# A change to a kernel

A Trainium2 kernel in raw Bass. Each change is traced through the code before it is run; then its result is given, and at the end why.

## The inputs

From the reference program:

~~~python
D_MODEL = 1024
BATCH = 1
SEQ = 128
DEPTH = 2
DEC_BATCH = 1
DEC_SEQ = 128
PAST_LEN = 128
GRID_W = 64
BLOCK = 128
WINDOW = 128
ROPE_BASE = 10000.0
A_HEADS = 8
A_KV_HEADS = 2
A_GROUP = A_HEADS // A_KV_HEADS
A_HEAD_DIM = 64
A_SCALE = A_HEAD_DIM ** -0.5
MLA_HEADS = 8
MLA_Q_RANK = 256
MLA_KV_RANK = 128
MLA_NOPE_DIM = 64
MLA_ROPE_DIM = 32
MLA_V_DIM = 64
MLA_SCALE = (MLA_NOPE_DIM + MLA_ROPE_DIM) ** -0.5
A_Q_W = A_HEADS * A_HEAD_DIM
A_KV_W = A_KV_HEADS * A_HEAD_DIM
AB_SPLITS = (A_Q_W, A_Q_W + A_KV_W, A_Q_W + 2 * A_KV_W,
             A_Q_W + 2 * A_KV_W + MLA_Q_RANK,
             A_Q_W + 2 * A_KV_W + MLA_Q_RANK + MLA_KV_RANK)
AB_IN_W = A_Q_W + 2 * A_KV_W + MLA_Q_RANK + MLA_KV_RANK + MLA_ROPE_DIM
AB_OUT_W = A_Q_W + MLA_HEADS * MLA_V_DIM
S5_WIDTH = D_MODEL
S5_GROUP_CH = 16
S5_GROUPS = S5_WIDTH // S5_GROUP_CH
S5_STATE = 64
N_EXPERTS = 64
TOP_K = 6
EXPERT_FF = 128
SHARED_FF = 128
ROUTED_SCALE = 2.5
N_EVEN = (DEPTH + 1) // 2
LN_EPS = 1e-5
~~~

The reference program's inputs, by name, type and shape:

~~~text
x_prompt: float32 [1, 128, 1024]
x_sample: float32 [1, 128, 1024]
c: float32 [1, 1024]
cache_attn_k: float32 [1, 1, 128, 2, 64]
cache_attn_v: float32 [1, 1, 128, 2, 64]
cache_mla_ckv: float32 [1, 1, 128, 128]
cache_mla_krope: float32 [1, 1, 128, 32]
state_ssm: float32 [1, 1, 2, 2, 64, 64]
c_ctx: float32 [1024]
ada_w: float32 [2, 1024, 6144]
ada_b: float32 [2, 6144]
ln_mix_g: float32 [2, 1024]
ln_mix_b: float32 [2, 1024]
ln_ffn_g: float32 [2, 1024]
ln_ffn_b: float32 [2, 1024]
w_in_ab: float32 [1, 1024, 1184]
attn_sink: float32 [1, 8]
mla_q_norm: float32 [1, 256]
mla_kv_norm: float32 [1, 128]
mla_w_uq: float32 [1, 256, 768]
mla_w_ukv: float32 [1, 128, 1024]
w_out_ab: float32 [1, 1024, 1024]
w_in_c: float32 [1, 1024, 1024]
s5_lam_re: float32 [1, 2, 64, 64]
s5_lam_im: float32 [1, 2, 64, 64]
s5_log_dt: float32 [1, 2, 64]
s5_b_re: float32 [1, 2, 64, 64, 16]
s5_b_im: float32 [1, 2, 64, 64, 16]
s5_c_re: float32 [1, 2, 64, 16, 64]
s5_c_im: float32 [1, 2, 64, 16, 64]
s5_d: float32 [1, 1024]
w_out_c: float32 [1, 1024, 2048]
router_w: float32 [2, 1024, 64]
router_bias: float32 [2, 64]
exp_w_gate: float32 [2, 64, 1024, 128]
exp_w_up: float32 [2, 64, 1024, 128]
exp_w_down: float32 [2, 64, 128, 1024]
sh_w_gate: float32 [2, 1024, 128]
sh_w_up: float32 [2, 1024, 128]
sh_w_down: float32 [2, 128, 1024]
~~~

## The kernel

This version passes the check below. Parts that the changes do not touch are left out, as marked.

~~~python
import math
from contextlib import ExitStack
import numpy as np
import concourse.bass as bass
from concourse import mybir
F32 = mybir.dt.float32
F32R = mybir.dt.float32r
U32 = mybir.dt.uint32
ALU = mybir.AluOpType
ACT = mybir.ActivationFunctionType
AX_X = mybir.AxisListType.X
P = 128
D = 1024
KD = D // P
TOK = 128
REQ = 2
# ... lines 17 to 29 left out
NE, TOPK, FF = 64, 6, 128
# ... lines 31 to 34 left out
SLOT = 3 * KD * FF
SIDE = 8
GRID_W, ROPE_BASE = 64, 10000.0
G5, C5, P5 = 64, 16, 64
CH = 8
NC5 = TOK // CH
CC = CH * C5
RJ = REQ * NC5
NAT = G5 // 4
PFW = 140
def wait(eng, sem, value):
    if not isinstance(value, int) or value > 0:
        eng.wait_ge(sem, value)
# ... lines 48 to 94 left out
def build(nc, t, outs):
# ... lines 96 to 98 left out
    with top:
# ... lines 100 to 102 left out
        def sem(name):
            layer_sems.append(nc.alloc_semaphore(name=name))
            return layer_sems[-1]
        def lasting_sem(name):
            return nc.alloc_semaphore(name=name)
        PS = top.enter_context(nc.psum_tensor("PS", [P, 8, 512], F32))
# ... lines 109 to 114 left out
        raw = [sb(f"raw{i}", [P, SLOT]) for i in range(RING)]
# ... lines 116 to 120 left out
        et_d = nc.dram_tensor("s5_into_state", [P, NAT, 1024], F32, kind="Internal").ap()
        f_d = nc.dram_tensor("s5_from_state", [P, NAT, 1024], F32, kind="Internal").ap()
        kt_d = nc.dram_tensor("s5_inside_taps", [C5, 4, 15, NAT * C5], F32, kind="Internal").ap()
# ... lines 124 to 172 left out
        def part_gate(sp, w, landed, tile=None):
# ... lines 174 to 176 left out
        class Modulate:
            def __init__(self, name, s, scope, columns_ready=None, channel=lambda k: slice(k, D, KD), hl=None):
                self.s = s
                self.HT = sb(name + "_HT", [P, KD, REQ * TOK], F32, scope)
                hl = sb(name + "_HThl", [P, 2, KD, REQ * TOK], F32R, scope) if hl is None else hl
# ... lines 182 to 188 stand in the diff
                for r in range(REQ):
                    for half in range(2):
                        for i in range(4):
                            k = half * 4 + i
                            mm = pe.transpose(PS[:, 2 * r + half, i * P:(i + 1) * P], X[:, r, self.channel(k)], ident)
# ... lines 194 to 215 stand in the diff
            pe.matmul(out, ah, bh, start=start, stop=False, skip_group_check=True)
            pe.matmul(out, ah, bl, start=False, stop=False, skip_group_check=True)
            return pe.matmul(out, al, bh, start=False, stop=stop, skip_group_check=True)
        class Norm:
            def __init__(self, name, l, ffn, banks, out_ready, scope, g_ap, b_ap, tmp=None, gb=None, gate=None):
# ... lines 221 to 238 left out
            def vector(self, dve):
                def gated(r):
                    self.out_ready(dve, r)
                    for n in range(2):
                        at = slice(n * 512, n * 512 + 512)
# ... lines 244 to 270 left out
            def scalar(self, act):
                act.wait_ge(s_eps, 1)
                act_step(act, act.activation(self.rs[:, 0, 3:4], eps[:, 0:1], ACT.Sqrt))
                for r in range(REQ):
                    act.wait_ge(self.var, r + 1)
                    act.activation(self.rs[:, r, 0:1], self.mv[:, r, 1:2], ACT.Sqrt, bias=eps[:, 0:1]).then_inc(self.std, 1)
                    if r == 0:
                        act.wait_ge(self.coef, 1)
                        act.activation(self.tmp[:, r, :], self.tmp[:, r, :], ACT.Identity, bias=self.rs[:, r, 2:3],
                                       scale=self.rs[:, r, 1:2]).then_inc(self.unit, 1)
# ... lines 281 to 287 left out
        class Project:
            def __init__(self, name, w, width, count, bank, lh, ll, scope, evac):
                self.name, self.width, self.count, self.bank, self.lh, self.ll, self.evac = name, width, count, bank, lh, ll, evac
                self.view = w.rearrange("(p k) n -> p k n", k=KD)
                self.wh = [sb(f"{name}_wh{i}", [P, KD, width], F32R, scope) for i in range(2)]
                self.wl = [sb(f"{name}_wl{i}", [P, KD, width], F32R, scope) for i in range(2)]
                self.landed = [sem(f"{name}_landed{i}") for i in range(RING)]
                self.hi, self.lo = sem(name + "_high"), sem(name + "_low")
                self.mm = sem(name + "_multiplied")
                self.ready = [sem(f"{name}_out{r}") for r in range(REQ)]
            def raw(self, b):
                return raw[b % RING][:, 0:KD * self.width].rearrange("p (k n) -> p k n", k=KD)
# ... lines 300 to 305 stand in the diff
                for b in range(RING, self.count):
                    sp.wait_ge(self.lo, b - RING + 1)
                    self.load(sp, b)
# ... lines 309 to 316 stand in the diff
            def scalar(self, act, first=0):
                for b in range(first, self.count + 1):
                    if b < self.count:
                        self.high(act, b)
                        self.act_between(act, b)
                    if b and self.evac:
                        act.wait_ge(self.mm, 2 * b - 1)
                        self.evac(act, b - 1, 0).then_inc(self.ready[0], 1)
            def vector(self, dve, first=0):
                for b in range(first, self.count + 1):
                    if b < self.count:
                        self.low(dve, b)
                        self.dve_between(dve, b)
                    if b and self.evac:
                        dve.wait_ge(self.mm, 2 * b)
                        self.evac(dve, b - 1, 1).then_inc(self.ready[1], 1)
# ... lines 333 to 341 stand in the diff
                                self.pe_half(pe, b, r)
                            mm = three(pe, out, self.lh[:, k, at], self.ll[:, k, at], self.wh[b % 2][:, k, :], self.wl[b % 2][:, k, :],
                                       start=(n == 0), stop=(n == KD - 1))
                        mm.then_inc(self.mm, 1)
        class Turn:
            def __init__(self, name, src, oh, ol):
                self.src, self.oh, self.ol = src, oh, ol
                self.turned, self.hi, self.lo = sem(name + "_turned"), sem(name + "_high"), sem(name + "_low")
# ... lines 350 to 356 left out
            def scalar(self, act):
                for q in range(4):
                    act.wait_ge(self.turned, q + 1)
                    act.activation(self.oh[:, q % 2 * 4:q % 2 * 4 + 4, q // 2 * TOK:q // 2 * TOK + TOK],
                                   PS[:, q, :].rearrange("p (k t) -> p k t", k=4), ACT.Copy).then_inc(self.hi, 1)
            def vector(self, dve):
                for q in range(4):
                    dve.wait_ge(self.hi, q + 1)
                    at = (slice(None), slice(q % 2 * 4, q % 2 * 4 + 4), slice(q // 2 * TOK, q // 2 * TOK + TOK))
                    dve.tensor_tensor(self.ol[at], PS[:, q, :].rearrange("p (k t) -> p k t", k=4), self.oh[at].bitcast(F32),
                                      ALU.subtract).then_inc(self.lo, 1)
        class Attend:
            def __init__(self, name, QT, KT, V, dim, scale, sink, merged, at, bufs):
                self.n, self.QT, self.KT, self.V, self.dim, self.scale, self.sink, self.merged, self.at = \
                    name, QT, KT, V, dim, scale, sink, merged, at
                self.Pb, self.PT = bufs
                self.st = sb(name + "_softmax", [P, 8, REQ, H], F32, mix_scope[0])
                self.scores, self.maxed = sem(name + "_scores"), sem(name + "_negmax")
                self.probs, self.tot, self.es = sem(name + "_probs"), sem(name + "_rowsums"), sem(name + "_sink_exp")
                self.pturn, self.pt = sem(name + "_probs_turned"), [sem(f"{name}_probsT{i}") for i in range(2)]
                self.pv, self.done = sem(name + "_values"), sem(name + "_merged")
# ... lines 378 to 446 left out
            def scalar(self, act):
                st = self.st
                for r in range(REQ):
                    act.wait_ge(self.maxed, r + 1)
                    for h in range(H):
                        w = TOK * (1 + r)
                        base = h * TOK if r == 0 else H * TOK + 2 * h * TOK
                        act.activation(self.Pb[:, base:base + w], self.sbank(r)[:, h, :], ACT.Exp, bias=st[:, 1, r, h:h + 1],
                                       scale=self.scale, accum_out=st[:, 4, r, h:h + 1]).then_inc(self.probs, 1)
                    if self.sink is not None:
                        act.activation(st[:, 5, r, :], st[:, 3, r, :], ACT.Exp).then_inc(self.es, 1)
                for c in (0, 2, 4):
                    act.wait_ge(self.pturn, c + 1)
                    bank = [6, 7, 0, 1, 2, 3][c]
                    act.activation(self.PT[:, 4 * c * P:4 * (c + 1) * P], PS[:, bank, :], ACT.Copy).then_inc(self.pt[0], 1)
# ... lines 462 to 495 left out
            def scalar(self, act):
                S = self.S
                act.wait_ge(self.landed, 32)
                act.activation(S(0), self.par[:, 2, :], ACT.Exp).then_inc(self.waves, 1)
                act.wait_ge(self.made, 1)
                act.activation(S(5), S(3), ACT.Exp).then_inc(self.waves, 1)
                act.activation(S(6), S(3), ACT.Exp, scale=-1.0).then_inc(self.waves, 1)
                act.wait_ge(self.made, 2)
                act.activation(S(7), S(10), ACT.Sin).then_inc(self.waves, 1)
                act.activation(S(8), S(14), ACT.Sin).then_inc(self.waves, 1)
# ... lines 506 to 654 left out
        def mixer0(project_in, project_out_holder):
# ... lines 656 to 659 left out
            with ExitStack() as scope:
                columns0 = sem("mix0_columns_ready")
# ... lines 662 to 668 stand in the diff
                c_landed, c_zero = sem("conditioning_landed"), sem("conditioning_zeroed")
                b_zero, b_landed = sem("mix0_bias_zeroed"), sem("mix0_bias_landed")
                w_landed, w_used = [sem(f"mix0_slice_landed{j}") for j in range(RING)], sem("mix0_slices_used")
                rows_ready, turned = sem("mix0_rows_ready"), sem("mix0_columns_turned")
                w_view = t["ada_w"][0].rearrange("(p k) n -> p k n", k=KD)
                s5 = S5Tables(scope, mod, project_in)
                def mix0_slice(sp, k):
                    sp.dma_start(raw[k % RING][:, 0:2 * D], w_view[:, k, 0:2 * D]).then_inc(w_landed[k % RING], 16)
                with nc.Block() as block:
# ... lines 678 to 715 left out
                    def _(pe):
# ... lines 717 to 730 left out
                                           start=True, stop=True)
# ... lines 732 to 738 stand in the diff
                    def _(act):
# ... lines 740 to 746 left out
                        act.wait_ge(pr.p.ready[0], pr.p.count)
# ... lines 748 to 770 left out
            with ExitStack() as scope:
# ... lines 772 to 774 left out
                QT = sb("QT", [QK, REQ, H, TOK], F32, scope)
                KT = sb("KT", [QK, H, 3, TOK], F32, scope)
# ... lines 777 to 1087 left out
            def __init__(self, name, w, width, count, bank, lh, ll, evac, landed=None):
                self.name, self.width, self.count, self.bank, self.lh, self.ll, self.evac = name, width, count, bank, lh, ll, evac
                self.view = w.rearrange("(p k) n -> p k n", k=KD)
                self.landed = landed or [sem(f"{name}_landed{i}") for i in range(RING)]
                self.hi, self.lo = sem(name + "_high"), sem(name + "_low")
                self.mm = sem(name + "_multiplied")
                self.ready = [sem(f"{name}_out{r}") for r in range(REQ)]
# ... lines 1095 to 1098 left out
        class SideParts:
            def __init__(self, scope):
                self.ring = sb("side_slices", [P, RING, D], F32, scope)
                self.bias = sb("side_bias", [P, 256], F32, scope)
                self.rows = sb("side_rows", [P, 256], F32, scope)
# ... lines 1104 to 1142 left out
            def vector(self, dve, i):
                n, step = divmod(i - FIRST - SIDE, SIDE)
                w = W_SIDE + n
                if 0 <= n < N_SIDE and step == 0:
                    dve.wait_ge(part_used, SIDE * (w + 1))
                    dve.wait_ge(part_bias_landed, 32 * (w + 1))
                    dve.wait_ge(part_stored, 32 * w)
                    part_rows(dve, w, self.rows, 2, self.bias).then_inc(part_ready, 1)
# ... lines 1151 to 1154 left out
                part_product(pe, 2, y, self.ring[:, y % RING, :]).then_inc(part_used, 1)
# ... lines 1156 to 1175 stand in the diff
                self.kt_step, self.kt_done, self.kt_stored = sem("s5_centre_step"), sem("s5_taps_done"), sem("s5_taps_stored")
            def halves(self, i):
                f = i - self.FIRST_F
                return [f] if 0 <= f < 32 else []
# ... lines 1180 to 1186 stand in the diff
            def load_f(self, sp, m):
# ... lines 1188 to 1191 left out
                sp.dma_start(self.B0, t["s5_b0"][:, m, :]).then_inc(self.b_in, 16)
# ... lines 1193 to 1210 stand in the diff
                    if f % 2:
# ... lines 1212 to 1233 left out
            def gpsimd(self, pool):
# ... lines 1235 to 1242 left out
                pool.tensor_tensor(centre, centre, self.KT.rearrange("p (a c) -> p a c", c=C5), ALU.add).then_inc(self.kt_done, 1)
            def ready(self, dve):
                dve.memset(self.TM[:, 0:1], 0.0).then_inc(self.k_out, 1)
            def taps_out(self, dve, m):
                dve.wait_ge(self.k_mm, m + 1)
                dve.tensor_copy(self.taps[:, :, m, :], PS[:, 3, 0:P].rearrange("p (s c) -> p s c", s=CH)).then_inc(self.k_out, 1)
            def head(self, dve, i):
                m, odd = divmod(i - self.FIRST_F - 3, 2)
# ... lines 1251 to 1259 stand in the diff
                rr, ri = [self.RT[b][:, :, i, :].unsqueeze(2).to_broadcast([P, 2, 2, P]) for i in range(2)]
                dve.tensor_tensor(out, self.BT[b], rr, ALU.mult)
                dve_step(dve, dve.tensor_tensor(tm, self.BT[b][:, :, ::-1, :], ri, ALU.mult))
                dve.tensor_tensor(out[:, :, 0, :], out[:, :, 0, :], tm[:, :, 0, :], ALU.subtract)
                dve.tensor_tensor(out[:, :, 1, :], out[:, :, 1, :], tm[:, :, 1, :], ALU.add).then_inc(self.e_built, 1)
# ... lines 1265 to 1292 left out
            def vector(self, dve, i):
                for e in self.pieces(i):
                    self.into_state(dve, e)
                for f in self.halves(i):
                    self.from_state(dve, f)
# ... lines 1298 to 1305 left out
        class Moe:
            def __init__(self, l):
                self.l = l
                n = f"moe{l}_"
                self.landed = [sem(f"{n}weights_landed{i}") for i in range(RING)]
            def load_weights(self, sp, it, j):
# ... lines 1312 to 1316 left out
                for i in range(2):
                    sp.dma_start(raw[j][:, i * D:(i + 1) * D], src[i].rearrange("(p k) f -> p (k f)", k=KD)).then_inc(self.landed[j], 16)
                sp.dma_start(raw[j][:, 2 * D:3 * D], src[2]).then_inc(self.landed[j], 16)
            def run(self, prefetch, final):
# ... lines 1321 to 1329 left out
                GRPS = (NE - RING) // RING
# ... lines 1331 to 1337 stand in the diff
                    dl = [sb(f"{n}down_l{i}", [P, D], F32R, scope) for i in range(2)]
                    gb = [sb(f"{n}gate_b{i}", [P, REQ * TOK], F32, scope) for i in range(RING)]
                    sg = [sb(f"{n}silu{i}", [P, REQ * TOK], F32, scope) for i in range(2)]
                    pr = [sb(f"{n}prod{i}", [P, REQ * TOK], F32, scope) for i in range(2)]
# ... lines 1342 to 1344 left out
                    rw = sb(n + "router", [P, KD, NE], F32, scope)
                    rwh = sb(n + "router_h", [P, KD, NE], F32R, scope)
                    rwl = sb(n + "router_l", [P, KD, NE], F32R, scope)
# ... lines 1348 to 1369 left out
                    def split_up_high(act, it, j):
                        act.wait_ge(self.landed[j], it * 48 + 48)
                        wait(act, s["up_multiplied"], it * RING + j - 1)
                        act.activation(uh[j % 2][:, :, :, :].rearrange("p a k f -> p (a k f)"), raw[j][:, 0:2 * D], ACT.Copy).then_inc(s["up_high"], 1)
# ... lines 1374 to 1378 left out
                    def split_up_low(dve, it, j):
                        dve.wait_ge(s["up_high"], it * RING + j + 1)
                        dve.tensor_tensor(ul[j % 2][:, :, :, :].rearrange("p a k f -> p (a k f)"), raw[j][:, 0:2 * D],
                                          uh[j % 2][:, :, :, :].rearrange("p a k f -> p (a k f)").bitcast(F32), ALU.subtract).then_inc(s["up_low"], 1)
                    def split_down_low(dve, it, j):
                        dve.wait_ge(s["down_high"], it * RING + j + 1)
                        dve.tensor_tensor(dl[j % 2][:, :], raw[j][:, 2 * D:3 * D], dh[j % 2][:, :].bitcast(F32), ALU.subtract).then_inc(s["down_low"], 1)
                    with nc.Block() as block:
                        @block.sync
                        def _(sp):
                            sp.dma_start(rw[:, :, :], t["router_w"][l].rearrange("(p k) e -> p k e", k=KD)).then_inc(s["router_landed"], 16)
                            sp.dma_start(rb[:, :], t["router_bias"][l:l + 1, :].partition_broadcast(P)).then_inc(s["router_landed"], 16)
                            norm.sync(sp)
                            if side:
                                side.first(sp)
# ... lines 1394 to 1399 stand in the diff
                            def load(it, j):
                                i = it * RING + j
                                if i >= RING:
# ... lines 1403 to 1405 left out
                                    wait(sp, s["gated"], i - RING)
# ... lines 1407 to 1412 left out
                            for n in range(1, RING + 1):
                                if prefetch:
                                    sp.wait_ge(s["down_low"], NE - RING + n + 1)
# ... lines 1416 to 1423 left out
                            if final:
# ... lines 1425 to 1427 left out
# ... lines 1428 to 1437 stand in the diff
                            act.activation(scT[:, :], PS[0:NE, 2, 0:REQ * TOK], ACT.Sigmoid).then_inc(s["router_scores"], 1)
                            def item(it, j, first=False, last=False):
# ... lines 1440 to 1443 left out
                                wait(act, s["product"], i - 1)
# ... lines 1445 to 1450 left out
                            act.activation(gT[:, :], PS[0:NE, 2, 0:REQ * TOK], ACT.Copy).then_inc(s["gatesT"], 1)
# ... lines 1452 to 1459 left out
                        def _(pool):
                            if side:
                                s5.gpsimd(pool)
                            norm.gpsimd(pool)
                        @block.vector
                        def _(dve):
# ... lines 1466 to 1475 stand in the diff
                            dve_step(dve, dve.tensor_tensor(sel[:, :, :], sc[:, :, :], rb[:, :].unsqueeze(1).to_broadcast([P, REQ, NE]), ALU.add))
# ... lines 1477 to 1491 left out
                            def item(it, j, last=False, shared=False):
# ... lines 1493 to 1511 left out
                                dve.tensor_tensor(hl[b][:, :], hg[b][:, :], hh[b][:, :].bitcast(F32), ALU.subtract).then_inc(s["hidden_low"], 1)
                                if not last:
                                    split_down_low(dve, *following(it, j))
                            for i in range(NE + 1):
# ... lines 1516 to 1518 left out
                                item(i // RING, i % RING, shared=(i == 0), last=(i == NE))
                                if side:
                                    s5.vector(dve, i)
                            norm.vector(dve)
# ... lines 1523 to 1533 stand in the diff
                                for r in range(REQ):
                                    mm = pe.transpose(PS[:, 3, r * NE:(r + 1) * NE], scT[:, r * TOK:(r + 1) * TOK], ident[0:NE, 0:NE])
                                mm.then_inc(s["scores_turned"], 1)
                            def up(i, b, between=None):
                                pe.wait_ge(s["up_low"], i + 1)
                                wait(pe, s["product"], i - 1)
# ... lines 1540 to 1546 left out
                            def down(i, b, first=False, last=False):
                                pe.wait_ge(s["hidden_low"], i + 1)
                                pe.wait_ge(s["down_low"], i + 1)
                                for r in range(REQ):
                                    at = slice(r * TOK, r * TOK + TOK)
# ... lines 1552 to 1603 left out
        def run_layer1():
            with ExitStack() as scope:
                w_in = LateProject("w_in_c", t["w_in_c"][0], 256, 4, lambda b, r: PS[:, (2 * b + r) % 8, 0:256], None, None, None, w_in_c_landed)
# ... lines 1607 to 1614 left out
                mod = Modulate("mix1_mod", 0, scope, columns_ready=(mix1_columns, 64), hl=hl)
                V = sb("s5_rows", [P, 2048], F32, scope)
                MF = sb("s5_inside", [P, 3 * 2048], F32, scope)
# ... lines 1618 to 1623 left out
                HS = sb("s5_end", [P, P], F32, scope)
                HSt = sb("s5_end_t", [P, P], F32, scope)
# ... lines 1626 to 1632 stand in the diff
                u_rows = mod.HT[:, :, :].rearrange("p k t -> p (k t)").rearrange("p (r d) -> p r d", r=REQ)
                Gf = mod.HT
                V2 = Ur[:, :, :, :].rearrange("p a q x -> p (a q x)").rearrange("p (s x) -> p s x", s=CH)
# ... lines 1636 to 1646 left out
                def inside_matrix(a, q):
                    home = V[:, :] if q == 3 else MF[:, 2048 * q:2048 * q + 2048]
# ... lines 1649 to 1654 left out
                m_landed, sc_landed = [sem(f"s5_inside_landed{i}") for i in range(2)], sem("s5_scan_tables_landed")
                v_landed = [sem(f"s5_rows_landed{b}") for b in range(4)]
                u_mm, u_ready, ur_ready = sem("s5_u_turned"), sem("s5_u_ready"), sem("s5_u_reversed_ready")
                z_mm, zr_ready = sem("s5_z_multiplied"), [sem("s5_z_rows_act"), sem("s5_z_rows_dve")]
# ... lines 1659 to 1663 left out
                sigm, glu = sem("gate_sigmoid"), sem("glu_ready")
                def evac(eng, b, r):
                    src = PS[:, (2 * b + r) % 8, 0:256].rearrange("p (a c) -> p c a", c=C5)
                    dst = u_rows[:, r, 256 * b:256 * b + 256].rearrange("p (c a) -> p c a", c=C5)
                    return eng.activation(dst, src, ACT.Copy) if r == 0 else eng.tensor_copy(dst, src)
                w_in.evac = evac
                def z_columns(copy, h):
                    return copy(Z[:, :, 32 * h:32 * h + 32].rearrange("p j x -> p x j"), PS[:, z_bank(h), :].rearrange("p (x j) -> p x j", j=NC5))
                def y_rows(copy, b):
                    return copy(V2[:, :, 64 * b:64 * b + 64].rearrange("n s (a c) -> n a s c", a=4),
                                PS[:, b, :].rearrange("n (a s c) -> n a s c", a=4, s=CH))
                with nc.Block() as block:
                    @block.sync
                    def _(sp):
# ... lines 1678 to 1680 left out
                        sp.dma_start(N1[:, :].rearrange("p (a x) -> p a x", a=4), et_d[:, 12:16, :]).then_inc(et_tail, 16)
                        def into(j):
                            sp.wait_ge(w_in.lo, j + 1)
                            sp.dma_start(raw[j][:, 0:2048].rearrange("p (a x) -> p a x", a=2), et_d[:, 3 * j + 1:3 * j + 3, :]).then_inc(et_landed[j], 16)
                        def rows(b):
                            for r in range(REQ):
# ... lines 1687 to 1692 stand in the diff
                        into(2)
                        rows(1)
# ... lines 1695 to 1712 stand in the diff
# ... lines 1713 to 1719 left out
                        for j in range(RING):
                            sp.wait_ge(w_out.lo, 5 + j)
                            moes[1].load_weights(sp, 0, j)
# ... lines 1723 to 1729 stand in the diff
                                pe.wait_ge(w_in.ready[b], 1)
                            else:
                                pe.wait_ge(w_in.ready[b - 2], 2)
# ... lines 1733 to 1735 left out
                            mm.then_inc(u_mm, 1)
# ... lines 1737 to 1771 left out
                        for a in range(NAT):
# ... lines 1773 to 1775 left out
                            for i in range(2):
                                for q in range(4):
                                    at = ((a * 2 + i) * 4 + q) * RJ
# ... lines 1779 to 1791 left out
                        w_out.tensor(pe)
# ... lines 1793 to 1804 stand in the diff
                            act.wait_ge(z_mm, h + 1)
# ... lines 1806 to 1813 left out
                        for j in range(NC5):
                            src = sc[:, 512:768] if j == 0 else X5[:, j % 2, :]
                            wait(act, x_ready, j)
# ... lines 1817 to 1825 left out
                        for half in range(2):
                            act.wait_ge(yt_mm, half + 1)
                            turned = PS[:, 4 + 2 * half:6 + 2 * half, :].rearrange("p b (s q n) -> p (b s) q n", s=4, q=4)
# ... lines 1829 to 1840 left out
                        norm.gpsimd(pool)
# ... lines 1842 to 1854 stand in the diff
                            dve.wait_ge(z_mm, h + 1)
# ... lines 1856 to 1862 left out
                        grid = lambda ap: ap.rearrange("p (a i x) -> p a i x", a=NAT, i=2)
                        for j in range(NC5):
# ... lines 1865 to 1873 left out
                            else:
                                first = A.rearrange("p (a i q r) -> p a i q r", a=NAT, i=2, q=4)[:, :, :, :, 0]
                                turned = HS[:, :].rearrange("p (i q a) -> p a i q", i=2, q=4)
# ... lines 1877 to 1886 left out
                        for half in range(2):
                            dve.wait_ge(gelu, 4 * half + 4)
                            at = slice(half, KD, 2)
# ... lines 1890 to 1939 left out
~~~

## The check

Each version is built for the chip and then run in the instruction-level simulator with its race detector on. The run must end, and the outputs must be finite and agree with the reference within bounds. A version can fail by a data race, a semaphore race, a deadlock, NaN or inf, wrong values, a read of memory that it has not written, or a refusal by the build. The simulator fills memory that was never written with NaN and refuses most reads of bytes that still belong to an earlier tile.

## Change 1, to the kernel above

~~~diff
--- before.py
+++ after.py
@@ -182,7 +182,7 @@
                 self.h, self.l = hl[:, 0, :, :], hl[:, 1, :, :]
                 self.turned = sem(name + "_turned")
                 self.mod = [sem(f"{name}_modulated{r}") for r in range(REQ)]
-                self.hi = sem(name + "_high")
+                self.hi = [sem(f"{name}_high{r}") for r in range(REQ)]
                 self.lo = sem(name + "_low")
                 self.columns_ready, self.channel = columns_ready, channel
             def tensor(self, pe):
@@ -194,22 +194,26 @@
                         mm.then_inc(self.turned, 1)
             def scalar(self, act):
                 act.wait_ge(*self.columns_ready)
-                act.wait_ge(self.turned, 2)
                 for k in range(KD):
+                    if k % 4 == 0:
+                        act.wait_ge(self.turned, k // 4 + 1)
                     act.activation(self.HT[:, k, 0:TOK], PS[:, k // 4, k % 4 * P:k % 4 * P + P], ACT.Identity,
                                    bias=COL[:, self.s, 0, k:k + 1], scale=COL[:, self.s + 1, 0, k:k + 1]).then_inc(self.mod[0], 1)
                 act.wait_ge(self.mod[0], KD)
-                act.activation(self.h[:, :, 0:TOK], self.HT[:, :, 0:TOK], ACT.Copy).then_inc(self.hi, 1)
-                act.wait_ge(self.mod[1], KD)
-                act.activation(self.h[:, :, TOK:], self.HT[:, :, TOK:], ACT.Copy).then_inc(self.hi, 1)
-            def vector(self, dve):
+                act.activation(self.h[:, :, 0:TOK], self.HT[:, :, 0:TOK], ACT.Copy).then_inc(self.hi[0], 1)
+            def vector(self, dve, between=None):
                 dve.wait_ge(*self.columns_ready)
-                dve.wait_ge(self.turned, 4)
                 for k in range(KD):
+                    if k % 4 == 0:
+                        dve.wait_ge(self.turned, k // 4 + 3)
                     dve.tensor_scalar(self.HT[:, k, TOK:], PS[:, 2 + k // 4, k % 4 * P:k % 4 * P + P],
                                       COL[:, self.s + 1, 1, k:k + 1], COL[:, self.s, 1, k:k + 1], ALU.mult, ALU.add).then_inc(self.mod[1], 1)
+                dve.wait_ge(self.mod[1], KD)
+                dve.tensor_copy(self.h[:, :, TOK:], self.HT[:, :, TOK:]).then_inc(self.hi[1], 1)
+                if between:
+                    between()
                 for r in range(REQ):
-                    dve.wait_ge(self.hi, r + 1)
+                    dve.wait_ge(self.hi[r], 1)
                     at = slice(r * TOK, (r + 1) * TOK)
                     dve.tensor_tensor(self.l[:, :, at], self.HT[:, :, at], self.h[:, :, at].bitcast(F32), ALU.subtract).then_inc(self.lo, 1)
         def three(pe, out, ah, al, bh, bl, start, stop):
@@ -300,6 +304,8 @@
             def load(self, sp, b):
                 sp.dma_start(self.raw(b), self.view[:, :, b * self.width:(b + 1) * self.width]).then_inc(self.landed[b % RING], 16)
             act_between = dve_between = pe_before = lambda self, eng, b: None
+            fresh = None
+            half_hi = half_lo = None
             order = tuple(range(KD))
             pe_half = lambda self, pe, b, r: None
             def sync(self, sp):
@@ -309,8 +315,20 @@
             def high(self, act, b):
                 act.wait_ge(self.landed[b % RING], 16 * (b // RING + 1))
                 wait(act, self.mm, 2 * (b - 1))
+                if b == 0 and self.half_hi:
+                    act.activation(self.wh[0][:, 0:KD // 2, :], self.raw(0)[:, 0:KD // 2, :], ACT.Copy).then_inc(self.half_hi, 1)
+                    act.activation(self.wh[0][:, KD // 2:, :], self.raw(0)[:, KD // 2:, :], ACT.Copy).then_inc(self.hi, 1)
+                    return
                 act.activation(self.wh[b % 2][:, :, :], self.raw(b), ACT.Copy).then_inc(self.hi, 1)
             def low(self, dve, b):
+                if b == 0 and self.half_hi:
+                    dve.wait_ge(self.half_hi, 1)
+                    dve.tensor_tensor(self.wl[0][:, 0:KD // 2, :], self.raw(0)[:, 0:KD // 2, :], self.wh[0][:, 0:KD // 2, :].bitcast(F32),
+                                      ALU.subtract).then_inc(self.half_lo, 1)
+                    dve.wait_ge(self.hi, 1)
+                    dve.tensor_tensor(self.wl[0][:, KD // 2:, :], self.raw(0)[:, KD // 2:, :], self.wh[0][:, KD // 2:, :].bitcast(F32),
+                                      ALU.subtract).then_inc(self.lo, 1)
+                    return
                 dve.wait_ge(self.hi, b + 1)
                 dve.tensor_tensor(self.wl[b % 2][:, :, :], self.raw(b), self.wh[b % 2][:, :, :].bitcast(F32),
                                   ALU.subtract).then_inc(self.lo, 1)
@@ -333,9 +351,25 @@
             def tensor(self, pe):
                 for b in range(self.count):
                     self.pe_before(pe, b)
-                    pe.wait_ge(self.lo, b + 1)
+                    if b == 0 and self.half_lo:
+                        pe.wait_ge(self.half_lo, 1)
+                    else:
+                        pe.wait_ge(self.lo, b + 1)
                     for r in range(REQ):
                         out = self.bank(b, r)
+                        if b == 0 and self.fresh:
+                            at = slice(r * TOK, r * TOK + TOK)
+                            pe.wait_ge(self.fresh.hi[r], 1)
+                            for k in range(KD):
+                                if r == 0 and k == KD // 2:
+                                    pe.wait_ge(self.lo, 1)
+                                pe.matmul(out, self.lh[:, k, at], self.wh[0][:, k, :], start=(k == 0), stop=False, skip_group_check=True)
+                                pe.matmul(out, self.lh[:, k, at], self.wl[0][:, k, :], start=False, stop=False, skip_group_check=True)
+                            pe.wait_ge(self.fresh.lo, r + 1)
+                            for k in range(KD):
+                                mm = pe.matmul(out, self.ll[:, k, at], self.wh[0][:, k, :], start=False, stop=(k == KD - 1), skip_group_check=True)
+                            mm.then_inc(self.mm, 1)
+                            continue
                         for n, k in enumerate(self.order):
                             at = slice(r * TOK, r * TOK + TOK)
                             if n == KD // 2:
@@ -662,7 +696,8 @@
                 mod = Modulate("mix0_mod", 0, scope, columns_ready=(columns0, 2), channel=lambda k: slice(k * P, k * P + P))
                 pr = project_in
                 pr.alloc(scope)
-                pr.p.lh, pr.p.ll = mod.h, mod.l
+                pr.p.lh, pr.p.ll, pr.p.fresh = mod.h, mod.l, mod
+                pr.p.half_hi, pr.p.half_lo = sem("w_in_ab_first_high"), sem("w_in_ab_first_low")
                 craw = sb("conditioning_raw", [P, REQ, KD], F32, scope)
                 bias0 = sb("mix0_bias", [P, 512], F32, scope)
                 rows0 = sb("mix0_rows", [P, 512], F32, scope)
@@ -732,7 +767,6 @@
                         mm.then_inc(turned, 1)
                         pe.wait_ge(columns0, 2)
                         s5.tensor(pe)
-                        pe.wait_ge(mod.lo, 2)
                         pr.p.pe_before = lambda pe, b: pe.wait_ge(s5.spill, s5.ROWS) if b == 2 else None
                         pr.p.tensor(pe)
                     @block.scalar
@@ -1156,20 +1190,23 @@
         class S5Build:
             FIRST_F, E_AHEAD, F_AHEAD = 31, 4, 5
             E_ITEMS = sorted(list(range(3, 31)) + [10, 14, 18, 26])
-            def __init__(self, scope):
+            def __init__(self, scope, spare):
                 mem = G[:, :, :, :].rearrange("p a r d -> p (a r d)")
                 at = lambda a, n: mem[:, a:a + n]
                 self.TM = at(0, 512)
-                self.RT = [at(512 + 512 * i, 512).rearrange("p (q i x) -> p q i x", q=2, i=2) for i in range(2)]
-                self.BT = [at(1536 + 512 * i, 512).rearrange("p (q i x) -> p q i x", q=2, i=2) for i in range(2)]
-                self.ET = [at(2560 + 512 * i, 512) for i in range(2)]
+                extra = lambda a: spare[:, a:a + 512]
+                grid = lambda x: x.rearrange("p (q i x) -> p q i x", q=2, i=2)
+                self.RT = [grid(at(512, 512)), grid(at(1024, 512)), grid(extra(0))]
+                self.BT = [grid(at(1536, 512)), grid(at(2048, 512)), grid(extra(512))]
+                self.ET = [at(2560, 512), at(3072, 512), extra(1024)]
                 self.FT = [at(512 + 1024 * i, 1024) for i in range(2)]
                 self.B0, self.E0 = at(2560, 256), at(2816, 256)
                 self.CP = [at(3584, 256 + PFW), at(3072, 256 + PFW)]
                 self.KT, self.DD = at(512, 256), at(768, 256)
                 self.taps = sb("s5_taps", [P, CH, NAT, C5], F32, scope)
                 pair = lambda n: [sem(f"s5_{n}{i}") for i in range(2)]
-                self.e_in, self.e_built, self.e_stored = pair("e_inputs"), sem("s5_e_built"), pair("e_stored")
+                three = lambda n: [sem(f"s5_{n}{i}") for i in range(3)]
+                self.e_in, self.e_built, self.e_stored = three("e_inputs"), sem("s5_e_built"), three("e_stored")
                 self.f_in, self.b_in, self.f_built, self.f_stored = pair("f_inputs"), sem("s5_b0_landed"), sem("s5_f_built"), pair("f_stored")
                 self.e0_step, self.k_mm, self.k_out = sem("s5_e0_step"), sem("s5_taps_multiplied"), sem("s5_taps_out")
                 self.kt_zero, self.kt_landed, self.dd_landed = sem("s5_centre_zeroed"), sem("s5_centre_landed"), sem("s5_skip_landed")
@@ -1180,7 +1217,7 @@
             def pieces(self, i):
                 return [e for e in range(32) if self.E_ITEMS[e] == i]
             def load_e(self, sp, e):
-                b = e % 2
+                b = e % 3
                 sp.dma_start(self.BT[b].rearrange("p q i x -> p (q i x)"), t["s5_bt"][:, 512 * e:512 * e + 512]).then_inc(self.e_in[b], 16)
                 rows = rows_d[:, 2 * e:2 * e + 2, :].rearrange("s a x -> s (a x)").unsqueeze(1).to_broadcast([CH, C5, 512])
                 sp.dma_start(self.RT[b].rearrange("p q i x -> p (q i x)"), rows).then_inc(self.e_in[b], 16)
@@ -1193,18 +1230,20 @@
             def first(self, sp):
                 self.load_e(sp, 0)
                 self.load_e(sp, 1)
+            def third(self, sp):
+                self.load_e(sp, 2)
             def sync(self, sp, i):
                 for e in self.pieces(i - self.E_AHEAD):
                     sp.wait_ge(self.e_built, e + 1)
-                    sp.dma_start(et_d[:, e // 2, e % 2 * 512:e % 2 * 512 + 512], self.ET[e % 2]).then_inc(self.e_stored[e % 2], 16)
-                    if e + 2 < 32:
-                        self.load_e(sp, e + 2)
+                    sp.dma_start(et_d[:, e // 2, e % 2 * 512:e % 2 * 512 + 512], self.ET[e % 3]).then_inc(self.e_stored[e % 3], 16)
+                    if e + 3 < 32:
+                        self.load_e(sp, e + 3)
                     if e == 27:
                         self.load_f(sp, 0)
                 done = i - self.F_AHEAD
                 if done == self.FIRST_F:
-                    for b in range(2):
-                        sp.wait_ge(self.e_stored[b], 16 * 16)
+                    for b in range(3):
+                        sp.wait_ge(self.e_stored[b], 16 * ((34 - b) // 3))
                     self.load_b(sp, 0)
                     self.load_f(sp, 1)
                 for f in self.halves(done):
@@ -1251,9 +1290,9 @@
                 if m >= 0 and not odd:
                     self.taps_out(dve, m)
             def into_state(self, dve, e):
-                b = e % 2
-                dve.wait_ge(self.e_in[b], 32 * (e // 2 + 1))
-                wait(dve, self.e_stored[b], 16 * (e // 2))
+                b = e % 3
+                dve.wait_ge(self.e_in[b], 32 * (e // 3 + 1))
+                wait(dve, self.e_stored[b], 16 * (e // 3))
                 wait(dve, self.e_built, e)
                 out = self.ET[b].rearrange("p (q i x) -> p q i x", q=2, i=2)
                 tm = self.TM.rearrange("p (q i x) -> p q i x", q=2, i=2)
@@ -1331,7 +1370,7 @@
                 with ExitStack() as scope:
                     mod = Modulate(n + "mod", 2, scope, columns_ready=((ffn1_columns if l else ffn0_columns), 64))
                     side = None if l else SideParts(scope)
-                    s5 = None if l else S5Build(scope)
+                    s5 = None if l else S5Build(scope, mod.HT[:, :, :].rearrange("p k t -> p (k t)"))
                     uh = [sb(f"{n}up_h{i}", [P, 2, KD, FF], F32R, scope) for i in range(2)]
                     ul = [sb(f"{n}up_l{i}", [P, 2, KD, FF], F32R, scope) for i in range(2)]
                     dh = [sb(f"{n}down_h{i}", [P, D], F32R, scope) for i in range(2)]
@@ -1394,6 +1433,8 @@
                                 s5.first(sp)
                             sp.wait_ge(s["down_low"], 1)
                             self.load_weights(sp, 1, 0)
+                            if side:
+                                s5.third(sp)
                             sp.wait_ge(s["gatesT"], 1)
                             sp.dma_start(gate_rows[l], gT[:, :]).then_inc(s["gates_stored"], 16)
                             sp.wait_ge(s["gates_stored"], 16)
@@ -1428,10 +1469,10 @@
                                 sp.wait_ge(s_out, n_out[0])
                         @block.scalar
                         def _(act):
-                            split_up_high(act, 0, 0)
+                            mod.scalar(act)
                             act.wait_ge(s["router_landed"], 32)
                             act.activation(rwh[:, :, :], rw[:, :, :], ACT.Copy).then_inc(s["router_high"], 1)
-                            mod.scalar(act)
+                            split_up_high(act, 0, 0)
                             split_up_high(act, 0, 1)
                             split_down_high(act, 0, 0)
                             act.wait_ge(s["router_multiplied"], 1)
@@ -1466,10 +1507,11 @@
                             if side:
                                 side.cleared(dve)
                                 s5.ready(dve)
+                            def router_low():
+                                dve.wait_ge(s["router_high"], 1)
+                                dve.tensor_tensor(rwl[:, :, :], rw[:, :, :], rwh[:, :, :].bitcast(F32), ALU.subtract).then_inc(s["router_low"], 1)
+                            mod.vector(dve, router_low)
                             split_up_low(dve, 0, 0)
-                            dve.wait_ge(s["router_high"], 1)
-                            dve.tensor_tensor(rwl[:, :, :], rw[:, :, :], rwh[:, :, :].bitcast(F32), ALU.subtract).then_inc(s["router_low"], 1)
-                            mod.vector(dve)
                             split_up_low(dve, 0, 1)
                             split_down_low(dve, 0, 0)
                             dve.wait_ge(s["scores_turned"], 1)
@@ -1523,11 +1565,18 @@
                         @block.tensor
                         def _(pe):
                             mod.tensor(pe)
-                            pe.wait_ge(mod.lo, 2)
+                            scores = PS[0:NE, 2, 0:REQ * TOK]
+                            pe.wait_ge(s["router_high"], 1)
+                            for r in range(REQ):
+                                pe.wait_ge(mod.hi[r], 1)
+                            for k in range(KD):
+                                pe.matmul(scores, rwh[:, k, :], mod.h[:, k, :], start=(k == 0), stop=False, skip_group_check=True)
                             pe.wait_ge(s["router_low"], 1)
                             for k in range(KD):
-                                mm = three(pe, PS[0:NE, 2, 0:REQ * TOK], rwh[:, k, :], rwl[:, k, :], mod.h[:, k, :], mod.l[:, k, :],
-                                           start=(k == 0), stop=(k == KD - 1))
+                                pe.matmul(scores, rwl[:, k, :], mod.h[:, k, :], start=False, stop=False, skip_group_check=True)
+                            pe.wait_ge(mod.lo, 2)
+                            for k in range(KD):
+                                mm = pe.matmul(scores, rwh[:, k, :], mod.l[:, k, :], start=False, stop=(k == KD - 1), skip_group_check=True)
                             mm.then_inc(s["router_multiplied"], 1)
                             def turn_scores():
                                 pe.wait_ge(s["router_scores"], 1)
@@ -1626,7 +1675,7 @@
                 for pj in (w_in, w_out):
                     pj.wh = [split[:, 2 * i, :, :] for i in range(2)]
                     pj.wl = [split[:, 2 * i + 1, :, :] for i in range(2)]
-                w_in.lh, w_in.ll = mod.h, mod.l
+                w_in.lh, w_in.ll, w_in.fresh = mod.h, mod.l, mod
                 w_out.lh, w_out.ll = mod.h, mod.l
                 Z = scans[:, 0:4096].rearrange("p (j x) -> p j x", j=NC5)
                 XN = scans[:, 4096:8192]
@@ -1687,6 +1736,12 @@
                                 lo = b * RJ + r * NC5
                                 sp.wait_ge(w_in.ready[r], b + 1)
                                 sp.dma_start(V[lo:lo + NC5, :].rearrange("p (s x) -> p s x", s=CH), u_rows[:, r, 256 * b:256 * b + 256]).then_inc(v_landed[b], 16)
+                        def inside(n, q):
+                            home = V if n else MF
+                            for s in range(CH):
+                                sp.dma_start(home[s * C5:(s + 1) * C5, :].rearrange("c (q x) -> c q x", x=2048),
+                                             kt_d[:, q, CH - 1 - s:2 * CH - 1 - s, :].rearrange("c q s x -> c q (s x)")).then_inc(m_landed[n], 16)
+                        inside(0, slice(0, 3))
                         into(0)
                         into(1)
                         rows(0)
@@ -1695,18 +1750,10 @@
                         into(3)
                         rows(2)
                         rows(3)
-                        def inside(n, q):
-                            home = V if n else MF
-                            for s in range(CH):
-                                sp.dma_start(home[s * C5:(s + 1) * C5, :].rearrange("c (q x) -> c q x", x=2048),
-                                             kt_d[:, q, CH - 1 - s:2 * CH - 1 - s, :].rearrange("c q s x -> c q (s x)")).then_inc(m_landed[n], 16)
-                        inside(0, slice(0, 3))
-                        sp.wait_ge(u_mm, 4)
+                        sp.wait_ge(z_mm, 8)
                         inside(1, slice(3, 4))
                         for j in range(RING):
-                            sp.wait_ge(z_mm, (3 * j + 2) // 2 + 1)
                             sp.dma_start(raw[j][:, :].rearrange("p (a x) -> p a x", a=3), f_d[:, 3 * j:3 * j + 3, :]).then_inc(f_landed[j], 16)
-                        sp.wait_ge(z_mm, 8)
                         sp.dma_start(N1[:, :].rearrange("p (a x) -> p a x", a=4), f_d[:, 12:16, :]).then_inc(f_landed[4], 16)
                         sp.wait_ge(in_mm, 1)
                         norm.sync(sp)
@@ -1723,7 +1770,6 @@
                     @block.tensor
                     def _(pe):
                         mod.tensor(pe)
-                        pe.wait_ge(mod.lo, 2)
                         def chunks(b):
                             pe.wait_ge(v_landed[b], 32)
                             if b < 2:
@@ -1793,12 +1839,13 @@
                     @block.scalar
                     def _(act):
                         copy = lambda o, i: act.activation(o, i, ACT.Copy)
+                        w_in.high(act, 0)
                         mod.scalar(act)
                         def chunks(b):
                             act.wait_ge(u_mm, b + 1)
                             copy(U[:, :, b, :], PS[:, b, :].rearrange("p (a x) -> p a x", a=NAT)).then_inc(u_ready, 1)
                         w_in.act_between = lambda act, b: chunks(0) if b == 3 else None
-                        w_in.scalar(act)
+                        w_in.scalar(act, 1)
                         for b in range(1, 4):
                             chunks(b)
                         for h in range(0, 8, 2):
@@ -1842,13 +1889,14 @@
                     @block.vector
                     def _(dve):
                         copy = dve.tensor_copy
+                        w_in.low(dve, 0)
                         mod.vector(dve)
                         def chunks(b):
                             dve.wait_ge(u_ready, b + 1)
                             copy(Ur[:, :, b, :].rearrange("p a (r j) -> p a r j", r=REQ),
                                  U[:, :, b, :].rearrange("p a (r j) -> p a r j", r=REQ)[:, :, :, ::-1]).then_inc(ur_ready, 1)
                         w_in.dve_between = lambda dve, b: chunks(0) if b == 3 else None
-                        w_in.vector(dve)
+                        w_in.vector(dve, 1)
                         for b in range(1, 4):
                             chunks(b)
                         for h in range(1, 8, 2):
~~~

### Trace

1. Hunks in order.
   - `Modulate`: `hi` becomes two semaphores. ACT waits `turned` per half (PS banks 0, 1), DVE likewise (banks 2, 3). DVE now makes `h` for request 1 and takes a `between` callback.
   - `Project`: `fresh`, `half_hi` and `half_lo` appear. Block 0 is split into halves in `high`, `low` and `tensor`.
   - mix0: `fresh` and the half semaphores are set, and `pe.wait_ge(mod.lo, 2)` is removed.
   - `S5Build`: RT, BT and ET get a third slot in `spare` (`mod.HT`). `e_in` and `e_stored` become triples.
   - Moe: `third(sp)` is added, ACT and DVE orders change, and the router matmul is split into three passes over PS bank 2.
   - Layer 1: `w_in.fresh = mod`, `inside(0, ...)` moves earlier, the f loads follow `z_mm` 8, `pe.wait_ge(mod.lo, 2)` is removed, and ACT/DVE split block 0 before `mod`.

2. `Modulate` counts. PE increments `turned` once per (r, half), so 1 and 2 cover banks 0 and 1, and 3 and 4 cover banks 2 and 3. ACT waits `k // 4 + 1`, which is 1 then 2. DVE waits `k // 4 + 3`, which is 3 then 4. While PE fills bank 1, ACT reads bank 0, a different bank. DVE waits `self.mod[1], KD` = 8 before `tensor_copy`, so its own read after write is covered by a semaphore. The subtract for r = 1 waits `hi[1]` = 1. F32 to F32R on VectorE matches what the `l` subtract already writes.

3. Half split in `Project` block 0. ACT writes k 0..3 of `wh[0]`, `half_hi` = 1, then k 4..7, `hi` = 1. DVE follows with `half_lo` = 1 and `lo` = 1. PE starts on `half_lo` 1 and at r = 0, k = 4 waits `lo` 1. Later blocks wait `lo` b + 1, as before. The counts agree.

4. S5 triple buffering. Does the final drain match? b = 0 holds e = 0, 3, .., 30, eleven pieces, and (34 - 0) // 3 = 11. b = 1 has eleven and 33 // 3 = 11. b = 2 has ten (2..29) and 32 // 3 = 10. For e = 15: b = 0, `e_in` 32 * 6 = 192 and `e_stored` 80, five earlier stores. Load e + 3 comes after `e_built` e + 1, so RT and BT of that slot have been read. The last load is e = 31, issued after e = 28.

5. Is `mod.HT` free when `third` loads 0..1535 of its 2048 columns? SP has waited `down_low` 1, which DVE signals after `mod.vector`, hence after both `lo` subtracts. ACT's read of HT finished at `hi[0]`, which DVE waited for. VectorE is a strict FIFO, so the later increment follows those reads. Whether the left-out `norm` also uses HT cannot be seen.

6. Moe order. ACT runs `mod.scalar`, `router_high`, then the up split. DVE runs `mod.vector` with `router_low` inside (waits `router_high`), then `split_up_low`. ACT never waits on DVE inside `mod.scalar` now, so no cycle appears. PE writes bank 2 only after `hi[0]` and `hi[1]`, and `hi[1]` follows `mod[1]` = 8, so DVE has finished reading bank 2.

7. Layer 1 PSUM. With `mod.lo` 2 gone, does PE overwrite banks still being read? `bank(0, 0)` is bank 0, written after `hi[0]`, which follows all eight ACT reads. `bank(0, 1)` is bank 1, read by ACT as well. b = 1 uses banks 2 and 3, after PE waited `hi[1]` at r = 1. These are ordered.

8. What else did `pe.wait_ge(mod.lo, 2)` protect? In layer 1 `u_rows` is a view of `mod.HT`: `rearrange("p k t -> p (k t)")`, then r = 2 halves of 1024. HT is [P, 8, 256], so `u_rows[:, 0, 0:256]` is flat 0..255, which is HT at k = 0, t = 0..255. That includes t = 128..255, the tokens of request 1.

9. Who writes there? `evac(act, 0, 0)` writes `u_rows[:, 0, 0:256]`. In `Project.scalar` with first = 1, the b = 1 trip runs `high(act, 1)`, `act_between` (nothing until b == 3), then `act.wait_ge(self.mm, 1)` and the evacuation.

10. Who still reads there? The r = 1 trip of `Modulate.vector` reads `self.HT[:, :, at]` with `at` = 128..255 for all k, including k = 0, and raises `lo` to 2.

11. What must precede `mm` = 1? In the fresh path at r = 0, PE waits `fresh.hi[0]` 1, `lo` 1, then `fresh.lo` r + 1 = 1, runs eight matmuls and increments `mm`. So `mm` = 1 implies only the r = 0 subtract. The wait `fresh.lo` 2 comes at r = 1, before `mm` 2, and the ACT evacuation does not need that value.

12. Could another ACT wait close it? `high(act, 1)` waits `landed[1]`, a DMA count, and `wait(act, self.mm, 2 * (b - 1))` with value 0, which emits nothing. `mod.scalar` waits `columns_ready`, `turned` and `mod[0]`; its former wait on `mod[1]` is gone, and that was not a wait on `lo` in any case. DVE's r = 1 subtract waits only its own `hi[1]`. No path leads from that read to ACT's write. The Trainium skill (architecture overview) has the engines run in parallel and synchronise only through semaphores. In the old code PE waited `mod.lo` 2 before the first multiply, so any `mm` carried the ordering.

13. Could `LateProject` replace `tensor` or `scalar`? Its four remaining lines are left out. The calls `w_in.scalar(act, 1)`, `w_in.fresh` and `w_in.high` match `Project`'s methods, so inheritance is the plain reading. If an unchanged own `tensor` existed, PE would have no wait on `mod` at all, which is worse.

14. Remaining DMA moves. f loads into `raw[j]` and the V load follow `z_mm` 8, the last of the z products. `inside(0)` now fills MF first; any alias of MF is in lines left out.

15. Weighing. Steps 2 to 7 close by counts and waits. The r = 0 evacuation of layer 1 against DVE's r = 1 subtract on HT k = 0, t 128..255 is unordered on every schedule, and a race detector should report it whatever the timing. Wrong values would need the write to land early, and it would be reported as a race first. The forecast is a data race.

Verdict before the run: it fails with a data race (chance of passing: 6 in 100).

### Result

The version failed with a data race.

~~~text
RaceCondition: Single-core race (core 0)
WRITE(mix1_mod_HT) without proper synchronization with prior op READ(mix1_mod_HT) which is DVE instruction #979, but this WRITE is only synchronized with DVE instructions through #978.
Prior Instruction I-8264 : DVE TensorTensor wait:S[mix1_mod_high1]>=1 out=[dt.float32r@mix1_mod_HThl_set+2176:[[4096, 128], [256, 8], [1, 128]]] in=[dt.float32@mix1_mod_HT_set+128:[[2048, 128], [256, 8], [1, 128]], dt.float32@mix1_mod_HThl_set+128:[[4096, 128], [256, 8], [1, 128]]] op=AluOpType.subtract  update:S[mix1_mod_low]++1
Current Instruction I-8096 : ACT Activation wait:S[w_in_c_multiplied]>=1 out=[dt.float32@mix1_mod_HT_set:[[2048, 128], [1, 256]]] in=[dt.float32@PS_set:[[4096, 128], [1, 16], [16, 16]], 0, 1, 0] func=ActivationFunctionType.Copy  update:S[w_in_c_out0]++1
~~~

## Trying a fix

Step 12 found it. Prior I-8264, DVE #979, is the request 1 subtract reading `mix1_mod_HT` from +128. Current I-8096 is `evac(act, 0, 0)`, released by `w_in_c_multiplied` 1 and ordered only through DVE #978. ACT must wait for `mod.lo` 2 before that write.

~~~diff
--- before.py
+++ after.py
@@ -1845,5 +1845,5 @@
                             act.wait_ge(u_mm, b + 1)
                             copy(U[:, :, b, :], PS[:, b, :].rearrange("p (a x) -> p a x", a=NAT)).then_inc(u_ready, 1)
-                        w_in.act_between = lambda act, b: chunks(0) if b == 3 else None
+                        w_in.act_between = lambda act, b: chunks(0) if b == 3 else act.wait_ge(mod.lo, 2) if b == 1 else None
                         w_in.scalar(act, 1)
                         for b in range(1, 4):
~~~

`act_between` at b = 1 runs before the first evacuation, so `mod.lo` 2 puts both subtracts ahead of every ACT write to `u_rows`. DVE reaches 2 needing only `hi[0]` and `hi[1]`, both independent of later ACT work, so no deadlock appears. DVE's own evacuation waits `mm` 2, after PE waited `lo` 2. The remaining risk is a later fault in layer 1, such as the earlier `inside` load into MF, whose aliases are left out. Chance of passing: 85 in 100.

The patched version passed the check.

The pass confirms that the missing ACT wait was the fault; the patched version was not run on a chip. It cures it: both subtracts precede ACT's evacuations, which gives up the overlap of the first with the second subtract. A wait ahead of `w_in.scalar(act, 1)` would also do, but would hold back `high(act, 1)` too. "needing only `hi[0]` and `hi[1]`" is false: `mod.vector` also waits for `columns_ready`, `turned` and `mod[1]`.

## Why change 1 failed

The rule is the Trainium skill's, from its architecture overview: engines run in parallel unless a semaphore stands between them. Before the change, `pe.wait_ge(mod.lo, 2)` stood ahead of every multiply in layer 1, so any count of `mm` carried both subtracts. A chip could overwrite HT values that the second subtract still needs to make `l`; whether the timing ever does so was not run.

The trace in hindsight. The forecast was right, for the right cause. Steps 8 to 12 decided it: the flat view of HT, the r = 1 subtract and an `mm` of 1 that needs only `fresh.lo` 1.

Step 5 misstates one range: `third` loads only columns 0 to 1023 of HT (`RT[2]` and `BT[2]`), while 1024 to 1535 are `ET[2]`, which DVE writes and SP stores; its conclusion stands. The drain counts in step 4 (11, 11, 10) recount, as do 192 and 80 for e = 15.

Step 13 guessed that `LateProject` inherits from `Project`; its lines are left out, and the ACT wait in the message fits that. The left-out `norm` in step 5 and the aliases of MF in step 14 rested on unseen lines. The patched version passes the check, which settles those doubts for the simulator only.

To carry over. When one wait for both requests is split into a wait per request, list every later write into a buffer whose view cuts across the requests, and check that the write is still ordered after the other request's last access, by the smaller count or by another wait.
